# A change to a kernel

A Trainium2 kernel in Tile. Each change is traced through the code before it is run; then its result is given, and at the end why.

## The inputs

From the reference program:

~~~python
D_MODEL = 1024
BATCH = 1
SEQ = 2048
DEPTH = 1
DEC_BATCH = 8
DEC_SEQ = 8
PAST_LEN = 4096
PAGE_SIZE = 128
HEAD_DIM = 64
D_ATTN = D_MODEL // 2
D_RWKV = D_MODEL - D_ATTN
N_HEADS = D_ATTN // HEAD_DIM
N_KV_HEADS = 2
GQA_GROUP = N_HEADS // N_KV_HEADS
D_KV = N_KV_HEADS * HEAD_DIM
WINDOW = 128
BLOCK = 128
ROPE_THETA = 10000.0
RWKV_HEADS = D_RWKV // HEAD_DIM
D_DECAY_LORA = 32
D_A_LORA = 32
D_GATE_LORA = 96
D_SHIFT = 3 * D_RWKV + D_DECAY_LORA + D_A_LORA + D_GATE_LORA
D_IN = D_ATTN + 2 * D_KV + D_SHIFT
D_FF = 2816
CONV_W = 3
RMS_EPS = 1e-6
GN_EPS = 64e-5
NEG_INF = -1e30
kernel_name = "hymba_swa_sink_rwkv7_convffn_step"
_drawn_inputs = setup_inputs
def setup_inputs(seed: int = 0) -> dict:
    key = jax.random.key(seed)
    ks = jax.random.split(key, 32)
    nrm = lambda i, shape, s: jax.random.normal(ks[i], shape, jnp.float32) * s
    unif = lambda i, shape, lo, hi: jax.random.uniform(ks[i], shape, jnp.float32, lo, hi)
    L = DEPTH
    return {
        "x_prompt": nrm(0, (BATCH, SEQ, D_MODEL), 1.0),
        "x_sample": nrm(1, (DEC_BATCH, DEC_SEQ, D_MODEL), 1.0),
        "cache_k_win": nrm(2, (L, DEC_BATCH, WINDOW, N_KV_HEADS, HEAD_DIM), 1.0),
        "cache_v_win": nrm(3, (L, DEC_BATCH, WINDOW, N_KV_HEADS, HEAD_DIM), 1.0),
        "state_shift": nrm(4, (L, DEC_BATCH, D_SHIFT), 1.0),
        "state_wkv": nrm(5, (L, DEC_BATCH, RWKV_HEADS, HEAD_DIM, HEAD_DIM), 0.3),
        "state_conv": nrm(6, (L, DEC_BATCH, CONV_W - 1, D_FF), 1.0),
        "g_pre_mix": 1.0 + nrm(7, (L, D_MODEL), 0.05),
        "w_in": nrm(8, (L, D_MODEL, D_IN), D_MODEL ** -0.5),
        "attn_sinks": nrm(9, (L, N_HEADS), 0.5),
        "mu_shift": unif(10, (L, D_SHIFT), 0.0, 1.0),
        "w0": unif(11, (L, D_RWKV), -1.5, 1.5),
        "w_decay_up": nrm(12, (L, D_DECAY_LORA, D_RWKV), 0.1),
        "a0": nrm(13, (L, D_RWKV), 0.1),
        "w_a_up": nrm(14, (L, D_A_LORA, D_RWKV), 0.1),
        "w_g_up": nrm(15, (L, D_GATE_LORA, D_RWKV), D_GATE_LORA ** -0.5),
        "k_k": 0.85 + nrm(16, (L, D_RWKV), 0.05),
        "k_a": 1.0 + nrm(17, (L, D_RWKV), 0.05),
        "r_k": nrm(18, (L, RWKV_HEADS, HEAD_DIM), 0.1),
        "gn_w": 1.0 + nrm(19, (L, D_RWKV), 0.05),
        "gn_b": nrm(20, (L, D_RWKV), 0.01),
        "w_out": nrm(21, (L, D_MODEL, D_MODEL), D_MODEL ** -0.5),
        "g_post_mix": 1.0 + nrm(22, (L, D_MODEL), 0.05),
        "g_pre_ffn": 1.0 + nrm(23, (L, D_MODEL), 0.05),
        "w_ffn_in": nrm(24, (L, D_MODEL, 2 * D_FF), D_MODEL ** -0.5),
        "conv_w": nrm(25, (L, CONV_W, D_FF), CONV_W ** -0.5),
        "conv_b": nrm(26, (L, D_FF), 0.01),
        "w_ffn_out": nrm(27, (L, D_FF, D_MODEL), D_FF ** -0.5),
        "g_post_ffn": 1.0 + nrm(28, (L, D_MODEL), 0.05),
    }
def setup_inputs(seed=0):
    import zlib
    import numpy as np
    out = dict(_drawn_inputs(seed))
    spreads = {}
    factors = {'attn_sinks': 8.0, 'k_k': 4.585, 'gn_b': 7.68, 'conv_b': 8.0}
    for name, (base, spread) in spreads.items():
        noise = np.random.default_rng([zlib.crc32(name.encode()), seed]).standard_normal(out[name].shape)
        drawn = base * np.exp(spread * noise) if base else spread * noise
        out[name] = __import__('jax').numpy.asarray(drawn.astype(out[name].dtype))
    for name, factor in factors.items():
        out[name] = (out[name] * factor).astype(out[name].dtype)
    return out
~~~

## The kernel

This version passes the check below. Parts that the changes do not touch are left out, as marked.

~~~python
import math
from contextlib import ExitStack
import numpy as np
import concourse.bass as bass
import concourse.tile as tile
from concourse import mybir
F32 = mybir.dt.float32
F32R = mybir.dt.float32r
I32 = mybir.dt.int32
AF = mybir.ActivationFunctionType
ALU = mybir.AluOpType
AX = mybir.AxisListType
PSUM = bass.MemoryType.PSUM
DRAM = bass.MemoryType.DRAM
D = 1024
KT = 8
HD = 64
NH = 8
WIN = 128
DB = 8
DS = 8
NS = DB * DS
FF = 2816
NF = FF // 128
DSH = 1696
RMS_EPS = 1e-6
GN_EPS = 64e-5
T = 256
CH = 64
NC_ = T // CH
TW = T + NS
NB = T // 128
CDEC = math.exp(-0.5)
NEG = -1e30
UW, GT, GW = 288, 512, 512 + NS
XB, WB, WA, WC, XT = 11, 3, 2, 5, 6
V_MU, V_W0, V_A0, V_KK, V_KA, V_RK, V_GW, V_GB, V_GPRE = 0, 14, 18, 22, 26, 30, 34, 38, 42
NV = 50
def newton(v, out, src, scale, eps, tmp):
    x, t = tmp
    v.tensor_scalar(out=x, in0=src, scalar1=scale, scalar2=eps, op0=ALU.mult, op1=ALU.add)
    v.tensor_scalar(out=out.bitcast(I32), in0=x.bitcast(I32), scalar1=1, scalar2=None, op0=ALU.arith_shift_right)
    v.tensor_scalar(out=out.bitcast(I32), in0=out.bitcast(I32), scalar1=-1.0, scalar2=float(0x5F3759DF), op0=ALU.mult, op1=ALU.add)
    for _ in range(3):
        v.tensor_tensor(out=t, in0=out, in1=out, op=ALU.mult)
        v.scalar_tensor_tensor(out=t, in0=t, scalar=-0.5, in1=x, op0=ALU.mult, op1=ALU.mult)
        v.scalar_tensor_tensor(out=out, in0=t, scalar=1.5, in1=out, op0=ALU.add, op1=ALU.mult)
def rsqrt(nc, pool, out, src, scale, eps, n, p, tag="nr"):
    newton(nc.vector, out, src, scale, eps, [pool.tile([128, 8], F32, tag=tag, name=f"nr{i}", bufs=2)[:p, :n] for i in range(2)])
def groups(seq):
    return [(t0, min(GT, seq - t0) + (NS if t0 + GT >= seq else 0), t0 + GT >= seq) for t0 in range(0, seq, GT)]
def units(n):
    m = (n + UW - 1) // UW
    return [(i * (n // m), n // m) for i in range(m)]
class Seg:
    BUFS = {"k": 4}
    SHARED = {"v", "bv", "e", "arbk"}
    def __init__(self, c0, n, nb, nl, cl, sfx, scanm, prev, nxt):
        self.c0, self.n, self.nb, self.nl, self.cl, self.sfx = c0, n, nb, nl, cl, sfx
        self.scanm, self.prev, self.next = scanm, prev, nxt
class TagPools:
    def __init__(self, pools):
        self.pools = pools
    def tile(self, shape, dt, tag, **kw):
        return self.pools[tag].tile(shape, dt, tag=tag, **kw)
class Pools:
    EARLY = {"k", "r", "e1", "h", "ls0", "ls1", "cosT", "sinT", "dg", "rb", "e"}
    MID = {"q", "kx", "vt", "s", "pT", "sm"}
    def __init__(self, *pools):
        self.pools = pools
    def tile(self, shape, dt, tag, **kw):
        late, mid, early = self.pools
        return (early if tag in self.EARLY else mid if tag in self.MID else late).tile(shape, dt, tag=tag, **kw)
class Mixer:
    def __init__(self, tc, nc, a, seq, oT, pools):
        self.tc, self.nc, self.a, self.seq, self.oT = tc, nc, a, seq, oT
        self.cp, self.sp, self.pp, self.pa, self.dp = pools
        self.mp = self.sp
        self.gps = ExitStack()
        self.gp = self.gps.enter_context(tc.tile_pool(name="gp", bufs=2))
        self.banks = {}
        self.k_prev = None
        self.v_prev = None
        self.consts()
    def t2(self, name, w=512, p=128, dt=F32, tag="t2", bufs=None):
        t = self.sp.tile([128, w], dt, tag=tag, name=name, **({"bufs": bufs} if bufs else {}))
        return t if p == 128 else t[:p]
    def b4(self, shape, name, tag):
        return self.sp.tile(shape, F32, tag=tag, name=name, bufs={"G": 4, "s": 2, "Gs": 1, "st": 4}[tag])
    def ps(self, name, tag="wk"):
        tag = self.banks.get(tag, tag)
        pool = self.pa if tag == "at" else self.pp
        return pool.tile([128, 512], F32, tag=tag, name=name, bufs={"gm": 2, "in": 1, "at": 2, "wk": 2, "py": 1}[tag])
    def mixed(self, t0, n):
        g = min(t0 // GT, len(self.oT) - 1)
        return self.oT[g][:, :, t0 - GT * g:t0 - GT * g + n]
    def rsqrt(self, out, src, scale, eps, n, p=128, tag="nr"):
        rsqrt(self.nc, self.sp, out, src, scale, eps, n, p, tag)
    def consts(self):
        nc, cp, a = self.nc, self.cp, self.a
        for n, shape in (("vec", [128, NV]), ("ident", [128, 128]), ("ones", [128, 128])):
            t = cp.tile(shape, F32, name=n)
            nc.scalar.dma_start(out=t, in_=a[n])
            setattr(self, n, t)
        v = nc.vector
        vec = self.vec
        self.omu = cp.tile([128, 14], F32, name="omu")
        v.tensor_scalar(out=self.omu, in0=vec[:, V_MU:V_MU + 14], scalar1=-1.0, scalar2=1.0, op0=ALU.mult, op1=ALU.add)
        self.hw0 = cp.tile([128, 4], F32, name="hw0")
        v.tensor_scalar(out=self.hw0, in0=vec[:, V_W0:V_W0 + 4], scalar1=0.5, scalar2=None, op0=ALU.mult)
        self.ha0 = cp.tile([128, 4], F32, name="ha0")
        v.tensor_scalar(out=self.ha0, in0=vec[:, V_A0:V_A0 + 4], scalar1=0.5, scalar2=None, op0=ALU.mult)
        self.hkk = cp.tile([128, 4], F32, name="hkk")
        v.tensor_scalar(out=self.hkk, in0=vec[:, V_KK:V_KK + 4], scalar1=0.5, scalar2=None, op0=ALU.mult)
        self.hka = cp.tile([128, 4], F32, name="hka")
        v.tensor_scalar(out=self.hka, in0=vec[:, V_KA:V_KA + 4], scalar1=0.5, scalar2=None, op0=ALU.mult)
        self.oka = cp.tile([128, 4], F32, name="oka")
        v.tensor_scalar(out=self.oka, in0=vec[:, V_KA:V_KA + 4], scalar1=-0.5, scalar2=1.0, op0=ALU.mult, op1=ALU.add)
        self.scanm = cp.tile([128, TW], F32, name="scanm")
        nc.gpsimd.memset(self.scanm, 1.0)
        nc.gpsimd.memset(self.scanm[:, 0:T].rearrange("p (c t) -> p c t", t=CH)[:, :, 0:1], 0.0)
        nc.gpsimd.memset(self.scanm[:, T:TW].rearrange("p (c t) -> p c t", t=DS)[:, :, 0:1], 0.0)
        self.carry = cp.tile([128, 14, 1], F32, name="carry")
        nc.gpsimd.memset(self.carry, 0.0)
        self.nshift = cp.tile([128, 14, 8], F32, name="nshift")
        nc.gpsimd.memset(self.nshift, 0.0)
        self.S = []
        for i in range(2):
            s = cp.tile([128, 4, 128], F32, name=f"S{i}")
            nc.vector.memset(s, 0.0)
            self.S.append(s)
        self.si = 0
    def more_consts(self):
        nc, cp, a = self.nc, self.cp, self.a
        for n, shape in (("sel", [128, 32]), ("blockones", [128, 128]),
                         ("wkmask", [128, 128]), ("amask", [128, 256]), ("sink", [128, 8]), ("g_up", [96, 512]),
                         ("smask", [128, 128]), ("samask", [128, 160]), ("ssink", [128, 2]), ("sshift", [128, 14, 8])):
            t = cp.tile(shape, F32, name=n)
            nc.sync.dma_start(out=t, in_=a[n])
            setattr(self, n, t)
    def stacks(self):
# ... lines 142 to 147 left out
        for j in range(2):
            w = cp.tile([96, 512], F32R, name=f"lw{j}")
# ... lines 150 to 156 left out
        self.sel2 = cp.tile([40, 512], F32R, name="sel2")
        self.d2 = cp.tile([40, TW], F32R, name="d2")
# ... lines 159 to 162 left out
    def stack(self, t, s, j):
        nc = self.nc
        x = self.sp.tile([96, s.n], F32R, tag=f"ls{j}" + s.sfx, name="ls", bufs=1)
        q, o = slice(32 * j, 32 * j + 32), slice(32 - 32 * j, 64 - 32 * j)
        nc.scalar.copy(out=x[q], in_=t[q])
        nc.vector.tensor_copy(out=x[64:96], in_=t[q])
        nc.vector.tensor_tensor(out=x[o], in0=t[q], in1=x[q].bitcast(F32), op=ALU.subtract)
        return x
    def vcol(self, base, i, p=128):
        return self.vec[:p, base + i:base + i + 1]
    def prep_x(self, t0, n, c0):
        nc, sp, a = self.nc, self.sp, self.a
        xhi, xlo = self.xhi, self.xlo
        nt = (n + 127) // 128
        ss = sp.tile([128, 4], F32, tag="ss", name="ss", bufs=2)
# ... lines 178 to 184 left out
        rs = sp.tile([128, 4], F32, tag="rs", name="rs", bufs=2)
        self.rsqrt(rs[:w, :nt], ss[:w, :nt], 1.0 / D, RMS_EPS, nt, w)
        pb = self.ps("rb_ps", "in")
        for i in range(nt):
            dg = sp.tile([128, 128], F32, tag="dg", name="dg", bufs=1)
            nc.vector.tensor_scalar(out=dg[:w, :w], in0=self.ident[:w, :w], scalar1=rs[:w, i:i + 1], scalar2=None, op0=ALU.mult)
            nc.tensor.matmul(pb[:, i * 128:i * 128 + w], self.ones[:w, :], dg[:w, :w], start=True, stop=True)
        rb = self.t2("rb", w=T, tag="rb", bufs=1)
# ... lines 193 to 200 left out
    def gemm(self, src, m):
# ... lines 202 to 205 left out
        for k0 in (0, KT // 2):
            w = gp.tile([128, KT // 2, 128], F32, tag="w", name="w", bufs=6)
            nc.sync.dma_start(out=w[:, :, :m], in_=src[:, k0:k0 + KT // 2, :])
            wh = gp.tile([128, KT // 2, 128], F32R, tag="wh", name="wh", bufs=6)
            nc.scalar.copy(out=wh[:, :, :m], in_=w[:, :, :m])
            wl = gp.tile([128, KT // 2, 128], F32R, tag="wl", name="wl", bufs=6)
# ... lines 212 to 222 left out
    def f(self, s, tag, name, bufs):
        own = s.sfx and tag not in Seg.SHARED
        return self.sp.tile([128, s.n], F32, tag=tag + s.sfx if own else tag, name=name + s.sfx, bufs=Seg.BUFS.get(tag, 1) if own else bufs)
    def shift(self, i, pss, tag, bufs):
        nc, sp = self.nc, self.sp
        outs = []
        m = pss[0].shape[0]
        for s, ps in zip(self.segs, pss):
            r3 = lambda t: t.rearrange("p (b l) -> p b l", l=s.nl)
            out = self.f(s, tag, tag, bufs)
            h = sp.tile([128, s.nb, s.nl + 1], F32, tag="h" + s.sfx, name="h", bufs=2)[:m]
# ... lines 234 to 242 left out
    def rwkv_inputs(self):
        nc, a, v = self.nc, self.a, self.nc.vector
        segs = self.segs
        lo = self.shift(12, self.gemm(a["w_l"][:, :, 0:64], 64), "e", 6)
# ... lines 247 to 250 left out
        for s, t in zip(segs, sg):
# ... lines 252 to 254 left out
            s.EC = self.sp.tile([128, s.n // s.cl, 4], F32, tag="ec" + s.sfx, name="ec", bufs=2)
# ... lines 256 to 276 left out
    def pair_inputs(self, s, p, k, r, vt):
        nc, sp, v = self.nc, self.sp, self.nc.vector
# ... lines 279 to 290 left out
        e1 = sp.tile([128, n // s.cl, s.cl + 1], F32, tag="e1" + s.sfx, name="e1", bufs=2)
# ... lines 292 to 295 left out
        ar = sp.tile([128, n // 64, 128], F32, tag="arbk", name="ar", bufs=16)
        bk = sp.tile([128, n // 64, 128], F32, tag="arbk", name="bk", bufs=16)
# ... lines 298 to 316 left out
    def scores(self, G, ars, bks, mask):
        nc = self.nc
        pe, po = self.ps("sc_e"), self.ps("sc_o")
        for p in range(4):
            nc.tensor.matmul(pe[:, 128 * p:128 * p + 128], bks[p][0:64], ars[p][0:64], start=True, stop=True)
            nc.tensor.matmul(po[:, 128 * p:128 * p + 128], bks[p][64:128], ars[p][64:128], start=True, stop=True)
        m = mask.unsqueeze(1).to_broadcast([128, 4, 128])
        Gv = G.rearrange("p (q e) t -> p e q t", e=2)
        for i, ps in enumerate((pe, po)):
            nc.vector.tensor_tensor(out=Gv[:, i], in0=ps.rearrange("p (q t) -> p q t", t=128), in1=m, op=ALU.mult)
        return G
    def invert(self, Gs):
        nc, sp, v = self.nc, self.sp, self.nc.vector
        n = len(Gs)
        nb = n * 16
        dg = self.dp.tile([128, 1024], F32, tag="dg", name="dgr")
# ... lines 333 to 338 left out
        gb = sp.tile([128, 32, 32], F32, tag="iv", name="gb", bufs=2)
        nc.sync.dma_start(out=gb[:nb], in_=dg[:nb, :].rearrange("q (s t) -> q s t", t=32))
        tt = sp.tile([128, 32, 32], F32, tag="iv", name="tt", bufs=2)
        tmp = sp.tile([128, 256], F32, tag="ivt", name="tmp", bufs=1)
# ... lines 343 to 353 left out
        dx = self.dp.tile([128, 1024], F32, tag="dx", name="dxr")
        nc.sync.dma_start(out=dx[:nb, :], in_=xx[:nb].rearrange("q s t -> q (s t)"))
        dt = self.dp.tile([128, 1024], F32, tag="dt", name="dtr")
        nc.scalar.dma_start(out=dt[:nb, :], in_=tt[:nb].rearrange("q s t -> q (s t)"))
        for c, G in enumerate(Gs):
# ... lines 359 to 362 left out
            zt = sp.tile([64, 256], F32, tag="zt", name="zt", bufs=2)
# ... lines 364 to 374 left out
    def bk_tok(self, bks, name):
        nc = self.nc
        ps = self.ps("bkt")
        for p in range(4):
            nc.tensor.transpose(ps[:, 128 * p:128 * p + 128], bks[p], self.ident)
        t = self.t2(name, tag="bkt", bufs=2)
        nc.scalar.copy(out=t, in_=ps)
        return t
# ... lines 383 to 398 left out
    def outputs(self, py, G, uv, state):
        nc = self.nc
        hq = [slice(64 * h, 64 * h + 64) for h in range(NH)]
        for p in range(4):
            for i, (l, r) in enumerate(state(p)):
                nc.tensor.matmul(py[:, 128 * p:128 * p + 128], l, r, start=p == 0 and i == 0, stop=False)
        for h in range(NH):
            nc.tensor.matmul(py[:, hq[h]], G[:, h, 64:128], uv[:, hq[h]], start=False, stop=h == NH - 1)
    def chain(self, s, Gs):
        nc, sp, v = self.nc, self.sp, self.nc.vector
        AR, BK, V, EC = s.AR, s.BK, s.V, s.EC
        hh = [slice(0, 64), slice(64, 128)]
# ... lines 411 to 414 left out
        for c in range(NC_):
# ... lines 416 to 429 left out
            se = sp.tile([128, 4, 64], F32, tag="se", name="se", bufs=1)
# ... lines 431 to 441 left out
                py = self.ps("py", "py")
# ... lines 443 to 446 left out
    def groupnorm(self, y, w=128):
        nc, sp, v = self.nc, self.sp, self.nc.vector
        y3 = y[:w].rearrange("q (h d) -> q h d", d=HD)
        st = sp.tile([128, 8], F32, tag="st", name="st", bufs=4)[:w]
# ... lines 451 to 455 left out
        var = sp.tile([128, 8], F32, tag="st", name="var", bufs=4)[:w]
        v.tensor_reduce(out=var, in_=sq.rearrange("q (h d) -> q h d", d=HD), op=ALU.add, axis=AX.X)
        rs = sp.tile([128, 8], F32, tag="st", name="rsg", bufs=4)[:w]
        self.rsqrt(rs, var, 1.0 / HD, GN_EPS, 8, w, "nrg")
        v.tensor_tensor(out=y3, in0=y3, in1=rs.unsqueeze(2).to_broadcast([w, 8, HD]), op=ALU.mult)
    def finish(self, ys, s, t0):
        nc, v = self.nc, self.nc.vector
        n, BV, sg = s.n, s.BV, s.sg
        for p in range(0, 4, 2):
            pt, pg = self.ps("pt", "wk"), self.ps("pg", "wk")
            o = self.t2("fin", tag="rhs", bufs=2)
            o3, pt3, pg3 = [t.rearrange("q (j t) -> q j t", t=256)[:, :, 0:n] for t in (o, pt, pg)]
            for j in range(2):
                nc.tensor.matmul(pg3[:, j], self.g_up[:, 128 * (p + j):128 * (p + j) + 128], sg[0:96], start=True, stop=True)
            for j in range(2):
                for i, y in enumerate(ys):
                    w = min(128, n - 128 * i)
                    nc.tensor.transpose(pt3[:, j, 128 * i:128 * i + w], y[:w, 128 * (p + j):128 * (p + j) + 128], self.ident[:w, :w])
            for j in range(2):
                nc.scalar.activation(out=o3[:, j], in_=pt3[:, j], func=AF.Identity, scale=self.vcol(V_GW, p + j), bias=self.vcol(V_GB, p + j))
                nc.gpsimd.tensor_tensor(out=o3[:, j], in0=o3[:, j], in1=BV[p + j], op=ALU.add)
            v.tensor_tensor(out=o3, in0=o3, in1=pg3, op=ALU.mult)
            nc.sync.dma_start(out=self.mixed(t0, n)[4 + p:6 + p].rearrange("j q t -> q j t"), in_=o3)
    def qkv(self, g):
        nc, sp, a, v = self.nc, self.sp, self.a, self.nc.vector
        segs = self.segs
        for s in segs:
            c = self.seq if s.sfx else T * g
            s.tabs = [self.f(s, x, x, 1) for x in ("cosT", "sinT")]
            for t, x in zip(s.tabs, ("cosT", "sinT")):
                nc.scalar.dma_start(out=t, in_=a[x][:, c:c + s.n])
            s.q = sp.tile([128, 4, s.n], F32, tag="q" + s.sfx, name="q", bufs=1)
            s.kx = self.f(s, "kx", "kx", 2)
        for i in range(5):
            for s, ps in zip(segs, self.gemm(a["w_all"][12 + i], 128)):
                dst = s.q[:, i] if i < 4 else s.kx
                raw, sw = self.f(s, "e", "qraw", 6), self.f(s, "e", "qsw", 6)
                nc.scalar.copy(out=raw, in_=ps)
                for j in range(4):
                    o = 32 * (j ^ 1)
                    (nc.sync, nc.scalar)[j % 2].dma_start(out=sw[32 * j:32 * j + 32], in_=raw[o:o + 32])
                v.tensor_tensor(out=dst, in0=raw, in1=s.tabs[0], op=ALU.mult)
                v.tensor_tensor(out=sw, in0=sw, in1=s.tabs[1], op=ALU.mult)
                v.tensor_tensor(out=dst, in0=dst, in1=sw, op=ALU.add)
        for s, ps in zip(segs, self.gemm(a["w_all"][17], 128)):
            vraw = self.f(s, "e", "vraw", 6)
            nc.scalar.copy(out=vraw, in_=ps)
            w = min(s.n, 128)
            s.vts = sp.tile([w, s.n // w, 128], F32, tag="vt" + s.sfx, name="vts", bufs=1 if s.sfx else 2)
            pv = self.ps("pvt", "at")
            for i in range(s.n // w):
                nc.tensor.transpose(pv[:w, 128 * i:128 * i + 128], vraw[:, w * i:w * i + w], self.ident)
            nc.scalar.copy(out=s.vts, in_=pv[:w, 0:128 * (s.n // w)].rearrange("p (i d) -> p i d", d=128))
    def softmax(self, s, w, sink, nh, kw):
        nc, sp, v = self.nc, self.sp, self.nc.vector
        small = lambda n: sp.tile([128, 8], F32, tag="sm", name=n, bufs=10)[:w, :nh]
# ... lines 512 to 523 left out
    def attend(self, g, s):
        nc, sp, v = self.nc, self.sp, self.nc.vector
# ... lines 526 to 554 left out
        def values(i, kv, sk):
# ... lines 556 to 558 left out
            for kb in range(len(vs)):
                pt = self.ps("ppt", "at")
                for gi in range(4):
                    nc.tensor.transpose(pt[:, 128 * gi:128 * gi + 128], sk[:, gi, 128 * kb:128 * kb + 128], self.ident)
                pT = self.t2("pT", tag="pT", bufs=2)
                nc.scalar.copy(out=pT, in_=pt)
                nc.tensor.matmul(po[0][64 * kv:64 * kv + 64, :], vs[kb][:, 64 * kv:64 * kv + 64], pT, start=kb == 0, stop=kb == len(vs) - 1)
            if kv == 1:
                o = self.t2("ao", tag="pT", bufs=2)
                nc.scalar.copy(out=o, in_=po[0])
                nc.sync.dma_start(out=self.mixed(T * g + 128 * i, 128)[0:4].rearrange("j p t -> p j t"),
                                  in_=o.rearrange("p (j t) -> p j t", t=128))
# ... lines 571 to 578 left out
    def sample_attend(self, sg):
        nc, sp, a, v = self.nc, self.sp, self.a, self.nc.vector
# ... lines 581 to 584 left out
        qs = sp.tile([128, DB, 4, DS], F32, tag="bkt", name="qs", bufs=2)
# ... lines 586 to 588 left out
        for hb in range(2):
            s = sp.tile([128, 2, 192], F32, tag="rhs", name="ssc", bufs=2)
# ... lines 591 to 618 left out
        nc.sync.dma_start(out=self.mixed(self.seq, NS)[0:4].rearrange("j p t -> p j t"),
                          in_=o.rearrange("p (j t) -> p j t", t=NS))
    def sample_rwkv(self, s):
        nc, sp, a, v = self.nc, self.sp, self.a, self.nc.vector
        hh = [slice(0, 64), slice(64, 128)]
        SAR, SBK, V, SEC = [t[:, 0, :] for t in s.AR], [t[:, 0, :] for t in s.BK], s.V, s.EC
        G = s.G
        pv = self.ps("svt")
        for p in range(4):
            nc.tensor.transpose(pv[:64, 128 * p:128 * p + 128], V[p], self.ident)
        uv = self.t2("uvs", tag="bkt", bufs=2)
        nc.scalar.copy(out=uv[64:128], in_=pv[0:64])
        bkt = self.bk_tok(SBK, "bkts")
        bm = self.t2("bm", tag="bm", bufs=1).rearrange("q (b t) -> q b t", t=64)
        nc.scalar.dma_start(out=bm, in_=a["bmask"])
        sts = []
        for p in range(4):
            st = self.b4([128, DB, 128], "st0", "st")
            nc.gpsimd.memset(st, 0.0)
            for q in hh:
                nc.sync.dma_start(out=st[q, :, q], in_=a["s0T"][p, q])
            sts.append(st)
        def masked(x):
            def state(p):
                am = sp.tile([128, DB, 64], F32, tag="rhs", name="am", bufs=2)
                nc.gpsimd.tensor_tensor(out=am, in0=SAR[p][:, x:x + 64].unsqueeze(1).to_broadcast([128, DB, 64]), in1=bm, op=ALU.mult)
                return [(am[:, b, :], sts[p][:, b, :]) for b in range(DB)]
            return state
        self.solve(G, uv, masked(0))
        py = self.ps("spy", "py")
        self.outputs(py[0:64], G, uv, masked(64))
        y = self.t2("ysm", tag="y", bufs=1)
        nc.scalar.copy(out=y[0:64], in_=py[0:64])
        rm = sp.tile([128, DB], F32, tag="rm", name="rm", bufs=1)
        nc.scalar.dma_start(out=rm, in_=a["rowm2"])
        for p in range(4):
            um = self.b4([128, DB, 128], "um", "Gs")
            nc.gpsimd.tensor_tensor(out=um, in0=uv[:, 128 * p:128 * p + 128].unsqueeze(1).to_broadcast([128, DB, 128]),
                            in1=rm.unsqueeze(2).to_broadcast([128, DB, 128]), op=ALU.mult)
            st = sts[p]
            sn = sp.tile([128, DB, 64], F32, tag="rhs", name="sn", bufs=2)
            for hb in range(2):
                pS = self.ps("spS")
                nc.tensor.matmul(pS, bkt[:, 128 * p:128 * p + 128], um[:, 4 * hb:4 * hb + 4].rearrange("q b d -> q (b d)"),
                                 start=True, stop=True)
                p4 = pS.rearrange("q (b d) -> q b d", d=128)
                for q in hh:
                    v.tensor_tensor(out=sn[q, 4 * hb:4 * hb + 4], in0=p4[q, :, q], in1=st[q, 4 * hb:4 * hb + 4, q], op=ALU.add)
            nc.gpsimd.tensor_tensor(out=sn, in0=sn, in1=SEC[:, :, p].unsqueeze(2).to_broadcast([128, DB, 64]), op=ALU.mult)
            nc.sync.dma_start(out=a["o_wkv_s"][p], in_=sn)
        self.groupnorm(y, NS)
        self.finish([y], s, self.seq)
    def sample_place(self, on):
        self.sp, self.banks = (self.tp, {"wk": "gm", "py": "in", "at": "gm"}) if on else (self.mp, {})
    def sample_scores(self, sm):
        self.tp = self.gps.enter_context(self.tc.tile_pool(name="tp", bufs=1, reuse_waits="tile", side="right"))
        self.sample_place(True)
        sm.G = self.b4([128, NH, 128], "Gs", "Gs")
        self.scores(sm.G, [t[:, 0, :] for t in sm.AR], [t[:, 0, :] for t in sm.BK], self.smask)
        self.sample_place(False)
    def sample(self, sm):
# ... lines 680 to 685 left out
        ks = self.sp.tile([NS, 128], F32, tag="bm", name="ks", bufs=1)
# ... lines 687 to 693 left out
    def start(self, g, sample):
        gp = self.gp
        pr = Seg(0, T, 1, T, CH, "", self.scanm[:, 0:T], self.carry, self.carry)
        sm = Seg(T, NS, DB, DS, DS, "_s", self.scanm[:, T:TW], self.sshift if sample else None, self.nshift)
        self.segs = [pr, sm] if sample else [pr]
        self.xhi = gp.tile([128, KT, TW], F32R, tag="xhi", name="xhi", bufs=1)
        self.xlo = gp.tile([128, KT, TW], F32R, tag="xlo", name="xlo", bufs=1)
        self.prep_x(T * g, T, 0)
        if sample:
            self.prep_x(self.seq, NS, T)
# ... lines 704 to 730 left out
def y_rows(y, c):
    return y[64 * (c % 2):64 * (c % 2) + 64]
def mix_phase(tc, nc, a, seq, oT):
    with tc.tile_pool(name="cp", bufs=1) as cp, tc.tile_pool(name="sp", bufs=2) as sp, tc.tile_pool(name="mp", bufs=2) as mp, \
            tc.tile_pool(name="ep", bufs=2) as ep, tc.tile_pool(name="pp", bufs=2, space=PSUM) as pp, \
            tc.tile_pool(name="pa", bufs=2, space=PSUM) as pa, \
            tc.tile_pool(name="dp", bufs=2, space=DRAM) as dp:
# ... lines 738 to 746 left out
class FFN:
    def __init__(self, tc, nc, a, seq, oT, x2, xn, pools):
        self.tc, self.nc, self.a, self.seq, self.oT, self.x2, self.xn = tc, nc, a, seq, oT, x2, xn
        self.cp, self.sp, self.pp, self.pa = pools
        self.turn, self.bank, self.early = 0, False, True
        cp = self.cp
        self.ones = cp.tile([128, 128], F32, name="fones")
        nc.scalar.dma_start(out=self.ones, in_=a["ones"])
        self.gT = cp.tile([128, 3 * KT], F32, name="gT")
        nc.scalar.dma_start(out=self.gT, in_=a["gT"])
        self.cw = cp.tile([128, NF, 4], F32, name="cw")
        nc.scalar.dma_start(out=self.cw, in_=a["cw"])
        self.sconv = cp.tile([128, NF, DB, 2], F32, name="sconv")
        nc.scalar.dma_start(out=self.sconv, in_=a["sconv"])
        self.nconv = cp.tile([128, NF, DB, 2], F32, name="nconv")
        self.zcar = cp.tile([128, NF, 2], F32, name="zcar")
        nc.gpsimd.memset(self.zcar, 0.0)
    def ps(self, name, z=False):
        if z:
            return self.pp.tile([128, 512], F32, tag="z", name=name, bufs=4)
        self.bank = not self.bank
        pool, tag = (self.pa, "oa") if self.early or self.bank else (self.pp, "ob")
        return pool.tile([128, 512], F32, tag=tag, name=name, bufs=2)
    def t(self, tag, bufs, w, dt=F32, width=UW):
        return self.sp.tile([128, width], dt, tag=tag, name=tag, bufs=bufs)[:, :w]
    def weights(self, src):
        nc = self.nc
        w = self.t("w", WB, D, F32, D)
        nc.sync.dma_start(out=w, in_=src)
        self.turn += 1
        i = not self.early and self.turn % (WA + WC) >= WA
        wh, wl = [self.t(x + "ab"[i], (WA, WC)[i], D, F32R, D) for x in ("wh", "wl")]
        self.parts(wh, wl, w, nc.gpsimd)
        return wh, wl
    def parts(self, hi, lo, src, eng):
        self.nc.scalar.copy(out=hi, in_=src)
        eng.tensor_tensor(out=lo, in0=src, in1=hi.bitcast(F32), op=ALU.subtract)
    def square(self, acc, x, first):
        nc = self.nc
        if first:
            nc.scalar.activation(out=acc, in_=x, func=AF.Square)
        else:
            sq = self.t("sq", 2, x.shape[1])
            nc.scalar.activation(out=sq, in_=x, func=AF.Square)
            nc.gpsimd.tensor_tensor(out=acc, in0=acc, in1=sq, op=ALU.add)
    def rms(self, acc, w):
        v = self.nc.vector
        ps = self.ps("ms")[:, :w]
        self.nc.tensor.matmul(ps, self.ones, acc, start=True, stop=True)
        r = self.t("rb", 2, w)
        newton(v, r, ps, 1.0 / D, RMS_EPS, [self.t("nr", 2, w) for _ in range(2)])
        return r
    def mixed(self, t0, o, w, tag=("mx", KT, UW)):
        oT = self.oT[t0 // GT]
        t0 += o
        nc, a, v = self.nc, self.a, self.nc.vector
        hi, lo, m, st = [], [], [], {}
        def load():
            for k in range(KT):
                r = self.t("r", 3, w)
                nc.sync.dma_start(out=r, in_=oT[k, :, o:o + w])
                hi.append(self.t("oh", KT, w, F32R)), lo.append(self.t("ol", KT, w, F32R))
                self.parts(hi[k], lo[k], r, v)
        def product(c):
            wh, wl = self.weights(a["w_out"][c])
            ps = self.ps("mx")[:, :w]
            for i, (u, x) in enumerate(((wh, hi), (wh, lo), (wl, hi))):
                for k in range(KT):
                    nc.tensor.matmul(ps, u[:, 128 * k:128 * k + 128], x[k], start=i == 0 and k == 0, stop=i == 2 and k == KT - 1)
            m.append(self.t(tag[0], tag[1], w, F32, tag[2]))
            nc.scalar.copy(out=m[c], in_=ps)
            if c == 0:
                st["s"] = self.t("sa", 3, w)
            self.square(st["s"], m[c], c == 0)
        def norm():
            st["r"] = self.rms(st["s"], w)
        def residual(c0):
            if c0 == 0:
                st["s"] = self.t("sa", 3, w)
            for c in range(c0, c0 + KT // 2):
                x = self.t("xt", XT, w)
                nc.sync.dma_start(out=x, in_=a["xT"][:, c, t0:t0 + w])
                v.scalar_tensor_tensor(out=m[c], in0=m[c], scalar=self.gT[:, c:c + 1], in1=st["r"], op0=ALU.mult, op1=ALU.mult)
                v.tensor_tensor(out=m[c], in0=m[c], in1=x, op=ALU.add)
                nc.scalar.dma_start(out=self.x2[c, :, t0:t0 + w], in_=m[c])
                self.square(st["s"], m[c], c == 0)
        def store(c0):
            for c in range(c0, c0 + KT // 2):
                x = self.t("xt", XT, w)
                v.scalar_tensor_tensor(out=x, in0=m[c], scalar=self.gT[:, KT + c:KT + c + 1], in1=st["r"], op0=ALU.mult, op1=ALU.mult)
                nc.scalar.dma_start(out=self.xn[c, :, t0:t0 + w], in_=x)
        at = lambda f, c: lambda: f(c)
        two = lambda c: [product(c + i) for i in range(2)]
        rest = lambda: None
        return [load] + [at(two, c) for c in range(0, KT, 2)] + [rest, norm, at(residual, 0), at(residual, KT // 2), rest, norm,
                                                                 at(store, 0), at(store, KT // 2)]
    def load(self, t0, n, sample):
        nc, v = self.nc, self.nc.vector
        np_ = n - (NS if sample else 0)
        nblk = (n + 511) // 512
        blks = [(i * (n // nblk), n // nblk) for i in range(nblk)]
        xhi, xlo = [], []
        for k in range(KT):
            hi, lo = [self.t(x, XB, n, F32R, GW) for x in ("xhi", "xlo")]
            for o, w in units(n):
                r = self.t("r", 3, w)
                nc.sync.dma_start(out=r, in_=self.xn[k, :, t0 + o:t0 + o + w])
                self.parts(hi[:, o:o + w], lo[:, o:o + w], r, v)
            xhi.append(hi), xlo.append(lo)
        return t0, n, np_, blks, xhi, xlo, sample
    def project(self, grp, accs, fc, hid):
        nc, v = self.nc, self.nc.vector
        w2 = [self.weights(self.a["w2"][f]) for f in range(fc, fc + 2)]
        for o, w in grp[3]:
            for c in range(KT):
                q = slice(128 * c, 128 * c + 128)
                ps = self.ps("pf")[:, :w]
                for j in range(2):
                    (hh, hl), (wh, wl) = hid[j], w2[j]
                    nc.tensor.matmul(ps, wh[:, q], hh[:, o:o + w], start=j == 0, stop=False)
                    nc.tensor.matmul(ps, wh[:, q], hl[:, o:o + w], start=False, stop=False)
                    nc.tensor.matmul(ps, wl[:, q], hh[:, o:o + w], start=False, stop=j == 1)
                acc = accs[c][:, o:o + w]
                if fc == 0:
                    v.tensor_copy(out=acc, in_=ps)
                else:
                    v.tensor_tensor(out=acc, in0=acc, in1=ps, op=ALU.add)
            if fc == NF - 2:
                self.steps[0:0] = self.close(accs, grp[0], o, w, grp[-1])
                while grp[-1] and self.steps:
                    self.step()
    def close(self, accs, t0, o, w, last):
        nc, a, v = self.nc, self.a, self.nc.vector
        us = [slice(o + p, o + p + m) for p, m in units(w)]
        tag, bufs = ("ol", KT) if last else ("r", 3)
        todo = [(c, u) for c in range(KT) for u in us]
        xs, rs = [], []
        def load():
            c, u = todo[len(xs)]
            xs.append(self.t(tag, bufs, u.stop - u.start))
            nc.sync.dma_start(out=xs[-1], in_=self.x2[c, :, t0 + u.start:t0 + u.stop])
        if last:
            for _ in todo:
                load()
        ss = [self.t("sa", 3, u.stop - u.start) for u in us]
        for u, s in zip(us, ss):
            for c in range(KT):
                self.square(s, accs[c][:, u], c == 0)
        def norm():
            rs.extend(self.rms(s, s.shape[1]) for s in ss)
        def residual():
            for j, (c, u) in enumerate(todo):
                while len(xs) < min(j + bufs, len(todo)):
                    load()
                y = self.t("xt", XT, u.stop - u.start)
                v.scalar_tensor_tensor(out=y, in0=accs[c][:, u], scalar=self.gT[:, 2 * KT + c:2 * KT + c + 1], in1=rs[us.index(u)],
                                       op0=ALU.mult, op1=ALU.mult)
                (v if last and j % 2 == 0 else nc.gpsimd).tensor_tensor(out=y, in0=y, in1=xs[j], op=ALU.add)
                nc.scalar.dma_start(out=a["y"][c, :, t0 + u.start:t0 + u.stop], in_=y)
        return [norm, residual]
    def run(self, groups):
        a = self.a
        self.steps = []
        todo = None
        steps = lambda t0, n, _: [s for o, w in units(n) for s in self.mixed(t0, o, w)]
        t0, n, _ = groups[0]
        first = [s for i, (o, w) in enumerate(units(n)) for s in self.mixed(t0, o, w, ("acc", KT, GW) if i else ("mx", KT, UW))]
        m = len(first) // 2
        for i in range(m + 5):
            for j in (i, m + i - 5):
                if i < m if j == i else j >= m:
                    first[j]()
        self.early = False
        nxt = self.load(*groups[0])
        for gi in range(len(groups)):
            grp = nxt
            t0, n, np_, blks, xhi, xlo, sample = grp
            self.steps += steps(*groups[gi + 1]) if gi + 1 < len(groups) else []
            accs = None
            for fc in range(0, NF, 2):
                hid = []
                for f in range(fc, fc + 2):
                    hid.append(self.hidden(f, xhi, xlo, n, np_, blks, sample))
                    self.step()
                if todo:
                    self.project(*todo)
                    if fc:
                        self.step()
                if accs is None:
                    accs = [self.t("acc", KT, n, F32, GW) for _ in range(KT)]
                todo = (grp, accs, fc, hid)
            if gi + 1 < len(groups):
                nxt = self.load(*groups[gi + 1])
        self.project(*todo)
    def step(self):
        if self.steps:
            self.steps.pop(0)()
    def hidden(self, f, xhi, xlo, n, np_, blks, sample):
        nc, sp, a, v = self.nc, self.sp, self.a, self.nc.vector
        pss = []
        for g in range(2):
            wh, wl = self.weights(a["w1"][f, g])
            out = []
            for o, w in blks:
                ps = self.ps("pz", True)
                for k in range(KT):
# ... lines 953 to 955 left out
                    nc.tensor.matmul(ps[:, :w], wl[:, c], xhi[k][:, o:o + w], start=False, stop=k == KT - 1)
                out.append(ps)
            pss.append(out)
        cw = lambda j: self.cw[:, f, j:j + 1]
        z = sp.tile([128, 580], F32, tag="zz", name="zz", bufs=2)
        c = sp.tile([128, GW], F32, tag="c", name="c", bufs=2)
        nc.gpsimd.tensor_copy(out=z[:, 0:2], in_=self.zcar[:, f, :])
        zs = None
        if sample:
            zs = sp.tile([128, DB, DS + 2], F32, tag="zs", name="zs", bufs=2)
            nc.gpsimd.tensor_copy(out=zs[:, :, 0:2], in_=self.sconv[:, f])
        for ps, (o, w) in zip(pss[0], blks):
            m = min(w, np_ - o)
            nc.scalar.copy(out=z[:, 2 + o:2 + o + m], in_=ps[:, :m])
# ... lines 970 to 983 left out
        hh = sp.tile([128, GW], F32R, tag="hh", name="hh", bufs=4)
        hl = sp.tile([128, GW], F32R, tag="hl", name="hl", bufs=4)
# ... lines 986 to 988 left out
    def finish(self):
        self.nc.scalar.dma_start(out=self.a["o_conv"], in_=self.zcar)
        self.nc.scalar.dma_start(out=self.a["o_conv_s"], in_=self.nconv)
def ffn_phase(tc, nc, a, seq, oT, x2, xn):
    with ExitStack() as st:
        pool = lambda name, **kw: st.enter_context(tc.tile_pool(name=name, bufs=1, reuse_waits="tile", **kw))
        cp, pp, pa = pool("cp2"), pool("pp2", space=PSUM), pool("pa2", space=PSUM)
        tags = [["xhi", "xlo", "hh", "hl", "zz", "c", "whb", "wlb", "zs"], ["mx", "sa", "sq"], ["r", "oh", "ol", "w", "wha", "wla"],
                ["rb", "nr", "xt", "acc"]]
        m = FFN(tc, nc, a, seq, oT, x2, xn, (cp, TagPools({t: p for i, ts in enumerate(tags) for p in [pool(f"f{i}")] for t in ts}), pp, pa))
        m.run(groups(seq))
        m.finish()
def layout(inp):
    f = lambda x: np.ascontiguousarray(x, dtype=np.float32)
    o = {}
    xp, xs = np.asarray(inp["x_prompt"])[0], np.asarray(inp["x_sample"]).reshape(NS, D)
    seq = xp.shape[0]
    x = np.concatenate([xp, xs], 0)
# ... lines 1007 to 1020 left out
    def shift_tiles(v):
        v = np.asarray(v, np.float32).reshape(-1, DSH)
        out = np.zeros((14, 128, v.shape[0]), np.float32)
        for p in range(4):
            out[p] = v[:, 512 + 128 * p:640 + 128 * p].T
            out[4 + p] = v[:, 128 * p:128 * p + 128].T
            out[8 + p] = v[:, 1024 + 128 * p:1152 + 128 * p].T
        out[12, :64] = v[:, 1536:1600].T
        out[13, :96] = v[:, 1600:].T
        return out
# ... lines 1031 to 1039 left out
    o["ssink"] = f(np.tile(np.repeat(sink.reshape(2, 4).T, DS, axis=0), (4, 1)))
# ... lines 1041 to 1060 left out
def constants(seq):
# ... lines 1062 to 1091 left out
    pos = np.concatenate([np.arange(seq), np.tile(4096 + np.arange(DS), DB)]).astype(np.float32)
    ang = inv[:, None] * pos[None]
    cos, sin = np.cos(ang), np.sin(ang)
    o["cosT"] = np.ascontiguousarray(np.tile(cos, (4, 1)), dtype=np.float32)
    o["sinT"] = np.ascontiguousarray(np.concatenate([-sin, sin, -sin, sin], 0), dtype=np.float32)
    return o
def out_shapes(seq):
    return {"y": (KT, 128, seq + NS), "o_k": (128, 128), "o_v": (128, 128), "o_shift": (128, 14), "o_wkv": (128, 4, 64),
            "o_conv": (128, NF, 2), "o_k_s": (DB, WIN, 128), "o_v_s": (DB, WIN, 128), "o_shift_s": (128, 14, DB),
            "o_wkv_s": (4, 128, DB, HD), "o_conv_s": (128, NF, DB, 2)}
# ... lines 1102 to 1104 left out
    def unshift(t):
        t = t.transpose(1, 0, 2)
        rows = [t[4 + p] for p in range(4)] + [t[p] for p in range(4)] + [t[8 + p] for p in range(4)] + [t[12, :64], t[13, :96]]
        return np.concatenate(rows, 0).T
# ... lines 1109 to 1122 left out
def program(tc, nc, a, seq):
    with tc.tile_pool(name="xd", bufs=1, space=DRAM) as xd:
        gs = groups(seq)
        oT = [xd.tile([KT, 128, n], F32, name=f"oT{i}") for i, (_, n, _) in enumerate(gs)]
        x2 = xd.tile([KT, 128, seq + NS], F32, name="x2d")
        xn = xd.tile([KT, 128, seq + NS], F32, name="xnd")
        mix_phase(tc, nc, a, seq, oT)
        ffn_phase(tc, nc, a, seq, oT, x2, xn)
def kernel(**inputs):
    import concourse.bacc as bacc
    from concourse.bass_utils import run_bass_kernel_spmd
    arrays, seq = layout(inputs)
    nc = bacc.Bacc("TRN2", target_bir_lowering=False, num_devices=1, dynamic_dma_scratch_size=1024)
    a = {n: nc.dram_tensor("in_" + n, x.shape, mybir.dt.from_np(x.dtype), kind="ExternalInput").ap() for n, x in arrays.items()}
    for n, shape in out_shapes(seq).items():
        a[n] = nc.dram_tensor("out_" + n, shape, F32, kind="ExternalOutput").ap()
    with tile.TileContext(nc) as tc:
        program(tc, nc, a, seq)
    r = run_bass_kernel_spmd(nc, [{"in_" + n: x for n, x in arrays.items()}], core_ids=[0]).results[0]
    return assemble({n: r["out_" + n] for n in out_shapes(seq)}, inputs, seq)
~~~

## The check

Each version is built for the chip and then run in the instruction-level simulator with its race detector on. The run must end, and the outputs must be finite and agree with the reference within bounds. A version can fail by a data race, a semaphore race, a deadlock, NaN or inf, wrong values, a read of memory that it has not written, or a refusal by the build. The simulator fills memory that was never written with NaN and refuses most reads of bytes that still belong to an earlier tile. Tile gives a tile its slot at its first write; tiles of one tag take their slots in the order in which the code first writes them, while other ready work may be reordered; a deadlock over slots is found when the kernel is built. The race detector takes semaphore waits and drains, with what follows from them, as order. Queue order serves between TensorE's matmuls and transposes, except in the row-tile case below; on another engine it does not order a compute instruction's write after an earlier compute instruction's read, whatever the distance. It also counts as data races, when nothing orders them, two engines on one PSUM bank and 32-partition quadrant, reads included; two matmuls from different row tiles of one tiling mode into one bank and quadrant; and two Pool instructions in which different Q7 cores both read or both write the same 16 partitions, the cores being counted from each operand's start partition. A wait on an engine's compute instruction covers its earlier compute instructions. Most reads of SBUF or PSUM bytes last written under another tensor's name are refused, padding included.

## Change 1, to the kernel above

~~~diff
--- before.py
+++ after.py
@@ -32,8 +32,8 @@
 NB = T // 128
 CDEC = math.exp(-0.5)
 NEG = -1e30
-UW, GT, GW = 288, 512, 512 + NS
-XB, WB, WA, WC, XT = 11, 3, 2, 5, 6
+UW, GW = 310, 620
+XB, WB, WA, WC, XT = 10, 2, 2, 5, 4
 V_MU, V_W0, V_A0, V_KK, V_KA, V_RK, V_GW, V_GB, V_GPRE = 0, 14, 18, 22, 26, 30, 34, 38, 42
 NV = 50
 def newton(v, out, src, scale, eps, tmp):
@@ -48,7 +48,11 @@
 def rsqrt(nc, pool, out, src, scale, eps, n, p, tag="nr"):
     newton(nc.vector, out, src, scale, eps, [pool.tile([128, 8], F32, tag=tag, name=f"nr{i}", bufs=2)[:p, :n] for i in range(2)])
 def groups(seq):
-    return [(t0, min(GT, seq - t0) + (NS if t0 + GT >= seq else 0), t0 + GT >= seq) for t0 in range(0, seq, GT)]
+    n = seq + NS
+    m = (n - T + GW - 1) // GW
+    w = ((n - T + m - 1) // m + 3) // 4 * 4
+    cuts = [0] + [min(T + i * w, n) for i in range(m + 1)]
+    return [(t0, t1 - t0, t1 == n) for t0, t1 in zip(cuts, cuts[1:])]
 def units(n):
     m = (n + UW - 1) // UW
     return [(i * (n // m), n // m) for i in range(m)]
@@ -91,9 +95,13 @@
         tag = self.banks.get(tag, tag)
         pool = self.pa if tag == "at" else self.pp
         return pool.tile([128, 512], F32, tag=tag, name=name, bufs={"gm": 2, "in": 1, "at": 2, "wk": 2, "py": 1}[tag])
-    def mixed(self, t0, n):
-        g = min(t0 // GT, len(self.oT) - 1)
-        return self.oT[g][:, :, t0 - GT * g:t0 - GT * g + n]
+    def store(self, src, t0, c0):
+        n = src.shape[2]
+        for oT, (g0, m, _) in zip(self.oT, groups(self.seq)):
+            lo, hi = max(t0, g0), min(t0 + n, g0 + m)
+            if lo < hi:
+                self.nc.sync.dma_start(out=oT[c0:c0 + src.shape[1], :, lo - g0:hi - g0].rearrange("c p t -> p c t"),
+                                       in_=src[:, :, lo - t0:hi - t0])
     def rsqrt(self, out, src, scale, eps, n, p=128, tag="nr"):
         rsqrt(self.nc, self.sp, out, src, scale, eps, n, p, tag)
     def consts(self):
@@ -475,7 +483,7 @@
                 nc.scalar.activation(out=o3[:, j], in_=pt3[:, j], func=AF.Identity, scale=self.vcol(V_GW, p + j), bias=self.vcol(V_GB, p + j))
                 nc.gpsimd.tensor_tensor(out=o3[:, j], in0=o3[:, j], in1=BV[p + j], op=ALU.add)
             v.tensor_tensor(out=o3, in0=o3, in1=pg3, op=ALU.mult)
-            nc.sync.dma_start(out=self.mixed(t0, n)[4 + p:6 + p].rearrange("j q t -> q j t"), in_=o3)
+            self.store(o3, t0, 4 + p)
     def qkv(self, g):
         nc, sp, a, v = self.nc, self.sp, self.a, self.nc.vector
         segs = self.segs
@@ -566,8 +574,7 @@
             if kv == 1:
                 o = self.t2("ao", tag="pT", bufs=2)
                 nc.scalar.copy(out=o, in_=po[0])
-                nc.sync.dma_start(out=self.mixed(T * g + 128 * i, 128)[0:4].rearrange("j p t -> p j t"),
-                                  in_=o.rearrange("p (j t) -> p j t", t=128))
+                self.store(o.rearrange("p (j t) -> p j t", t=128), T * g + 128 * i, 0)
         last = None
         for i in range(NB):
             for kv in range(2):
@@ -616,8 +623,7 @@
                     nc.tensor.matmul(po[q_, 32 * b:32 * b + 32], vc[:, 4 * hb + b, q_], pT[:, 32 * b:32 * b + 32], start=False, stop=b == 3)
             nc.scalar.copy(out=o.rearrange("p (g b l) -> p b g l", g=4, l=DS)[:, 4 * hb:4 * hb + 4],
                            in_=po[:, 0:128].rearrange("p (b g l) -> p b g l", g=4, l=DS))
-        nc.sync.dma_start(out=self.mixed(self.seq, NS)[0:4].rearrange("j p t -> p j t"),
-                          in_=o.rearrange("p (j t) -> p j t", t=NS))
+        self.store(o.rearrange("p (j t) -> p j t", t=NS), self.seq, 0)
     def sample_rwkv(self, s):
         nc, sp, a, v = self.nc, self.sp, self.a, self.nc.vector
         hh = [slice(0, 64), slice(64, 128)]
@@ -771,10 +777,10 @@
         return self.sp.tile([128, width], dt, tag=tag, name=tag, bufs=bufs)[:, :w]
     def weights(self, src):
         nc = self.nc
-        w = self.t("w", WB, D, F32, D)
-        nc.sync.dma_start(out=w, in_=src)
         self.turn += 1
         i = not self.early and self.turn % (WA + WC) >= WA
+        w = self.t("w" if self.early or self.turn % 2 else "wb", WB, D, F32, D)
+        nc.sync.dma_start(out=w, in_=src)
         wh, wl = [self.t(x + "ab"[i], (WA, WC)[i], D, F32R, D) for x in ("wh", "wl")]
         self.parts(wh, wl, w, nc.gpsimd)
         return wh, wl
@@ -796,8 +802,7 @@
         r = self.t("rb", 2, w)
         newton(v, r, ps, 1.0 / D, RMS_EPS, [self.t("nr", 2, w) for _ in range(2)])
         return r
-    def mixed(self, t0, o, w, tag=("mx", KT, UW)):
-        oT = self.oT[t0 // GT]
+    def mixed(self, oT, t0, o, w):
         t0 += o
         nc, a, v = self.nc, self.a, self.nc.vector
         hi, lo, m, st = [], [], [], {}
@@ -813,7 +818,7 @@
             for i, (u, x) in enumerate(((wh, hi), (wh, lo), (wl, hi))):
                 for k in range(KT):
                     nc.tensor.matmul(ps, u[:, 128 * k:128 * k + 128], x[k], start=i == 0 and k == 0, stop=i == 2 and k == KT - 1)
-            m.append(self.t(tag[0], tag[1], w, F32, tag[2]))
+            m.append(self.t("mx", KT, w))
             nc.scalar.copy(out=m[c], in_=ps)
             if c == 0:
                 st["s"] = self.t("sa", 3, w)
@@ -824,7 +829,7 @@
             if c0 == 0:
                 st["s"] = self.t("sa", 3, w)
             for c in range(c0, c0 + KT // 2):
-                x = self.t("xt", XT, w)
+                x = self.t("r", 3, w)
                 nc.sync.dma_start(out=x, in_=a["xT"][:, c, t0:t0 + w])
                 v.scalar_tensor_tensor(out=m[c], in0=m[c], scalar=self.gT[:, c:c + 1], in1=st["r"], op0=ALU.mult, op1=ALU.mult)
                 v.tensor_tensor(out=m[c], in0=m[c], in1=x, op=ALU.add)
@@ -832,9 +837,8 @@
                 self.square(st["s"], m[c], c == 0)
         def store(c0):
             for c in range(c0, c0 + KT // 2):
-                x = self.t("xt", XT, w)
-                v.scalar_tensor_tensor(out=x, in0=m[c], scalar=self.gT[:, KT + c:KT + c + 1], in1=st["r"], op0=ALU.mult, op1=ALU.mult)
-                nc.scalar.dma_start(out=self.xn[c, :, t0:t0 + w], in_=x)
+                v.scalar_tensor_tensor(out=m[c], in0=m[c], scalar=self.gT[:, KT + c:KT + c + 1], in1=st["r"], op0=ALU.mult, op1=ALU.mult)
+                nc.scalar.dma_start(out=self.xn[c, :, t0:t0 + w], in_=m[c])
         at = lambda f, c: lambda: f(c)
         two = lambda c: [product(c + i) for i in range(2)]
         rest = lambda: None
@@ -908,20 +912,15 @@
         a = self.a
         self.steps = []
         todo = None
-        steps = lambda t0, n, _: [s for o, w in units(n) for s in self.mixed(t0, o, w)]
-        t0, n, _ = groups[0]
-        first = [s for i, (o, w) in enumerate(units(n)) for s in self.mixed(t0, o, w, ("acc", KT, GW) if i else ("mx", KT, UW))]
-        m = len(first) // 2
-        for i in range(m + 5):
-            for j in (i, m + i - 5):
-                if i < m if j == i else j >= m:
-                    first[j]()
+        steps = lambda gi: [s for o, w in units(groups[gi][1]) for s in self.mixed(self.oT[gi], groups[gi][0], o, w)]
+        for s in steps(0):
+            s()
         self.early = False
         nxt = self.load(*groups[0])
         for gi in range(len(groups)):
             grp = nxt
             t0, n, np_, blks, xhi, xlo, sample = grp
-            self.steps += steps(*groups[gi + 1]) if gi + 1 < len(groups) else []
+            self.steps += steps(gi + 1) if gi + 1 < len(groups) else []
             accs = None
             for fc in range(0, NF, 2):
                 hid = []
@@ -957,7 +956,7 @@
                 out.append(ps)
             pss.append(out)
         cw = lambda j: self.cw[:, f, j:j + 1]
-        z = sp.tile([128, 580], F32, tag="zz", name="zz", bufs=2)
+        z = sp.tile([128, GW + 4], F32, tag="zz", name="zz", bufs=2)
         c = sp.tile([128, GW], F32, tag="c", name="c", bufs=2)
         nc.gpsimd.tensor_copy(out=z[:, 0:2], in_=self.zcar[:, f, :])
         zs = None
@@ -994,7 +993,7 @@
         pool = lambda name, **kw: st.enter_context(tc.tile_pool(name=name, bufs=1, reuse_waits="tile", **kw))
         cp, pp, pa = pool("cp2"), pool("pp2", space=PSUM), pool("pa2", space=PSUM)
         tags = [["xhi", "xlo", "hh", "hl", "zz", "c", "whb", "wlb", "zs"], ["mx", "sa", "sq"], ["r", "oh", "ol", "w", "wha", "wla"],
-                ["rb", "nr", "xt", "acc"]]
+                ["nr", "rb"], ["acc", "xt", "wb"]]
         m = FFN(tc, nc, a, seq, oT, x2, xn, (cp, TagPools({t: p for i, ts in enumerate(tags) for p in [pool(f"f{i}")] for t in ts}), pp, pa))
         m.run(groups(seq))
         m.finish()
~~~

### Trace

1. The hunks, in order.
 - Constants: `GT` goes. UW is 310, GW 620, XB 10, WB 2, XT 4.
 - `groups`: a first group of T columns, then near-equal groups.
 - `Mixer.mixed` becomes `store`, which splits a write over the `oT` DRAM tiles. Three call sites change (`finish`, `attend`, `sample_attend`).
 - `weights`: `w` alternates between tags "w" and "wb".
 - `FFN.mixed`: takes `oT`, always uses tag "mx", takes the residual input from "r", and stores in place in `m[c]`.
 - `run`: the first group's units run in sequence; `steps(gi)`.
 - `hidden`: `z` is GW + 4 wide.
 - `ffn_phase`: five tag pools instead of four.

2. Group arithmetic. n = 2112 and m = (1856 + 619)//620 = 3. Then w = (1858//3 + 3)//4*4 = 622//4*4 = 620. The cuts are 0, 256, 876, 1496, min(2116, 2112) = 2112. The groups are (0, 256), (256, 620), (876, 620) and (1496, 616, last). `units` gives 1×256, 2×310, 2×310, 2×308. `blks` in `load` gives 1×256, 2×310, 2×310, 2×308. Every width is at most 512 fp32, so each output fits one PSUM bank. The last group has np_ = 552; its second block has m = min(308, 244) = 244, then 64 sample columns. `z` needs 2 + 620 = 622 of 624 columns. Part of `hidden` is left out; nothing is assumed of it.

3. Does `store` reach every column? The prompt piece [768, 1024) meets the cut 876 and becomes 108 + 148; [1280, 1536) becomes 216 + 40. The attention piece [768, 896) becomes 108 + 20. The sample piece [2048, 2112) lies in the last group. `src` is [128, 2, n] in `finish` and [128, 4, n] elsewhere; `oT[c0:c0 + src.shape[1], ...]` rearranged "c p t -> p c t" has the same shape. Partitions stay in dim 0 on the SBUF side. Closed by `lo, hi = max(t0, g0), min(t0 + n, g0 + m)`.

4. Space, in bytes per partition, each tile rounded up to 32.
 - cp2: 512 + 96 + 352 + 1408 + 1408 + 192 = 3968.
 - f0: xhi and xlo 2·10·2496 = 49920; hh and hl 8·2496 = 19968; zz 4992; c 4992; whb and wlb 40960; zs 640. Total 121472.
 - f1: 13·1248 = 16224.
 - f2: r 3744, oh and ol 19968, w 8192, wha and wla 16384. Total 48288.
 - f3: 4·1248 = 4992.
 - f4: acc 19968, xt 4992, wb 8192. Total 33152.
 
 The sum is 228096. The Trainium skill's SBUF page gives 224 KiB active, 229376; with the kernel's 1024-byte DMA scratch taken off, 228352 remain. The fit has 256 bytes to spare on this sum.

5. `weights`: `turn` now rises before `w` is taken, and `i` uses the same risen value as before. Each `w` is consumed in `parts` at once, so two slots per tag suffice. "wb" is in the f4 list, so `TagPools` finds it. The early phase uses "w" only.

6. In-place `store` inside `FFN.mixed`: `m[c]` was read by the x2 DMA and by `square` beforehand. Tile tracks the write after those reads, and no later step wants the old value, because `close` reads x2 from DRAM. The "r" tiles in `residual` are not held across steps. Closed.

7. Are all steps of the next group emitted before `self.load(*groups[gi + 1])`? `mixed` returns 13 steps, so two units make 26. A group makes 22 calls after `hidden` and 10 after `project`, 32 in all. Adding the closing steps of the previous group gives at most 26 + 4 = 30. It holds, but the 4 is new: `close` returns `[norm, residual]`, and `project` calls it once per block. In the old code a non-last group was 512 wide, one block, hence 2 closing steps.

8. Do four closing steps still finish before the accumulators are reused? Follow gi = 2, closing group 1 (620 columns, blocks (0, 310) and (310, 310)).
 - fc = 0: `hidden(0)`, step; `hidden(1)`, step (two mixed steps of group 3). Then `project` of group 1 with fc = 20. After block 0, `self.steps[0:0] = self.close(...)` puts [norm0, res0] in front. `while grp[-1] and self.steps` does nothing, since `grp[-1]` is False. After block 1 the list starts [norm1, res1, norm0, res0, ...]. `if fc: self.step()` is skipped at fc = 0. New `accs` tiles are named.
 - fc = 2: `hidden(2)`, step is norm1; `hidden(3)`, step is res1. Then `project` of group 2 with fc = 0 emits `v.tensor_copy(out=acc, in_=ps)`, the first write of the new accumulators. Only afterwards does `if fc: self.step()` emit norm0; res0 is emitted in the fc = 4 iteration.
 
 The "acc" tag has KT = 8 slots, all held by group 1's accumulators. Each of those is still to be read by res0: `in0=accs[c][:, u]` with u in columns 0 to 310. So the copies wait for res0.

9. Can reordering rescue this by running norm0 and res0 first? res0 needs `rs` from norm0, and norm0 needs a PSUM tile: `ps = self.ps("ms")`, tag "oa" or "ob", two slots each. `project` of group 2 takes its `ps("pf")` tiles from the same two tags, 16 of them (2 blocks × 8), all earlier in code than norm0's. Tiles of one tag are first written in code order. The first four pf tiles fill both tags; each is released only by its `tensor_copy`, which waits for an "acc" slot. The fifth and later pf tiles cannot start, and so neither can norm0's "ms" tile.
 
 The cycle is: copy of pf waits for the acc release, which waits for res0, which waits for norm0, which waits for a bank that the stuck pf tiles hold. No other branch frees an "acc" slot, since each of the eight old tiles is read by res0. The "z" banks are a separate tag and give no help.

10. Other group changes. Group 0 has one block, so its two closing steps, norm and res, run at fc = 2 before the new copies, and gi = 1 is free of the cycle. At gi = 3 group 2 again has two blocks, and the same cycle would come again. For the last group, `while grp[-1] and self.steps` drains everything, so it is not affected. "sa" holds at most three tiles at the closing point (one from `product`, two from `close`), which matches its three slots.

11. Weighing. The tight space sum fits, the DRAM split covers every column, and the in-place store is ordered. The accumulator slots at gi = 2 form a cycle on every schedule, because PSUM slots are handed out in code order and all eight "acc" slots await a step emitted later. The scheduler should find this while the kernel is built. The forecast is a deadlock; the lesser risk is a space refusal if the builder reserves a few hundred bytes more.

Verdict before the run: it deadlocks (chance of passing: 4 in 100).

### Result

The version deadlocked.

~~~text
DeadlockException: Deadlock detected!
Tile zs_31626 (needed by I-31627, InstTensorCopy from kernel.py::965) is waiting for a slot of tag 'zs' (without tag= or offset=, a tile's tag is its name) of pool 'f0' (bufs=2); all of that tag's slots are held by zs_31162, zs_31297.
Tile r_26699 (needed by I-26700, InstDMACopy from kernel.py::891) is waiting for a slot of tag 'r' (without tag= or offset=, a tile's tag is its name) of pool 'f2' (bufs=3); all of that tag's slots are held by r_26689, r_26691, r_26693.
Tile acc_26072 (needed by I-26422, InstTensorCopy from kernel.py::875) is waiting for a slot of tag 'acc' (without tag= or offset=, a tile's tag is its name) of pool 'f4' (bufs=8); all of that tag's slots are held by acc_20599, acc_20600, acc_20601, acc_20602, acc_20603, acc_20604, acc_20605, acc_20606.
Tile wha_26904 (needed by I-26906, InstTensorCopy from kernel.py::788) is waiting for a slot of tag 'wha' (without tag= or offset=, a tile's tag is its name) of pool 'f2' (bufs=2); all of that tag's slots are held by wha_26405, wha_26868.
Tile pf_26447 (needed by I-26448, InstMatmult from kernel.py::870) is waiting for a slot of tag 'oa' of pool 'pa2' (bufs=2); all of that tag's slots are held by pf_26415, pf_26431.
Tile pf_26455 (needed by I-26456, InstMatmult from kernel.py::870) is waiting for a slot of tag 'ob' of pool 'pp2' (bufs=2); all of that tag's slots are held by pf_26423, pf_26439.
Tile hh_26685 (needed by I-26687, InstTensorCopy from kernel.py::985) is waiting for a slot of tag 'hh' (without tag= or offset=, a tile's tag is its name) of pool 'f0' (bufs=4); all of that tag's slots are held by hh_25634, hh_25811, hh_26205, hh_26351.
Tile w_27351 (needed by I-27352, InstDMACopy from kernel.py::783) is waiting for a slot of tag 'w' (without tag= or offset=, a tile's tag is its name) of pool 'f2' (bufs=2); all of that tag's slots are held by w_27150, w_27279.
[cut]
~~~

## Trying a fix

Steps 8 and 9 found it: acc_26072 waits for acc_20599 to acc_20606, while pf_26447 and pf_26455 wait behind full "oa" and "ob". Four closing steps must precede the new group's first copies; the skipped step at fc = 0 is where two more belong.

~~~diff
--- before.py
+++ after.py
@@ -930,5 +930,5 @@
                 if todo:
                     self.project(*todo)
-                    if fc:
+                    for _ in range(1 if fc else 2):
                         self.step()
                 if accs is None:
~~~

After closing, fc = 0 emits norm1 and res1, and the two steps after `hidden` at fc = 2 emit norm0 and res0, before `project` copies. Mixed work needs 26 + 4 = 30 of 34 calls. The "sa" peak stays three and no tile is added. Left are the 256-byte space margin and anything the deadlock hid in the omitted lines of `hidden`. Chance of passing: 83 in 100.

The patched version passed the check.

The run confirms that two step calls after `project` at fc = 0 end the deadlock and that the tiles fit. It does not show how few extra steps would do, and the patched version was not run on a chip. "Four closing steps must precede" asks more than the slot rules do: ready work may be reordered, so a closing step emitted after the copies can still run first if nothing it needs waits behind them. What cannot come later is norm0, whose "ms" tile would queue behind the "pf" tiles. The patch cures the fault and keeps every part of the change. It gives up some spreading: group 0's single block now also has both closing steps emitted at fc = 0. The fixed 2 suits at most two blocks per group.

## Why change 1 failed

The rule comes from the message and the stated slot rules: a tile waits while all slots of its tag are held, and tiles of one tag are first written in code order. A deferred reader of the old accumulators must therefore be able to run before the copies that want their slots: neither it nor what it waits for may need a slot that is queued behind tiles which those copies must release. Emitting it and the bank it needs before the copies is one sure way.

In the earlier kernel the same lines met non-last groups of 512 columns, one block and two closing steps; the last group drained at once.

On a chip. The build stops while the instructions are being ordered, so no program exists and nothing reaches a chip.

The trace in hindsight. Steps 8 and 9 decided it: step 8 shows that two closing steps fit before the new "acc" copies while four were queued, and step 9 shows that reordering cannot help, because the "pf" tiles hold every bank ahead of "ms".

The numbers of steps 2, 7 and 4 hold when recounted: cuts 256, 876, 1496 and 2112; 32 step calls against at most 30 steps; a space sum of 228096.

The 256 spare bytes in step 4 rested on a guess, that only the 1024-byte scratch is taken off. The patched version has the same tiles and passed, so the space doubt of step 11 is settled, though not the exact spare. The repeat at gi = 3 in step 10 was not seen in the failing build; the patched version passes that point too. Step 2 set aside the left-out part of `hidden`, which the passing run now covers.

To carry over. When a change to group sizes splits a group into more blocks, recount the deferred closing steps that each block queues, and check that every reader of the old accumulators can run before the first write of the new ones. A reader emitted later is in danger when it, or a step it waits for, needs a tile of a tag whose earlier tiles wait for that write, as the "ms" tile did here.
